# A change to a kernel

A Trainium2 kernel in raw Bass. Each change is traced through the code before it is run; then its result is given, and at the end why.

## The inputs

From the reference program:

~~~python
D_MODEL = 1024
BATCH = 1
SEQ = 512
DEPTH = 1
ATTN_GROUPS = ((128, 1), (512, 4), (2048, 16))
ATTN_HEADS_PER_GROUP = 8
ATTN_HEAD_DIM = 64
ATTN_BLOCK = 128
N_ATTN_HEADS = len(ATTN_GROUPS) * ATTN_HEADS_PER_GROUP
ATTN_QKV_WIDTH = 3 * N_ATTN_HEADS * ATTN_HEAD_DIM
ATTN_OUT = ATTN_HEADS_PER_GROUP * ATTN_HEAD_DIM
GLA_HEADS = 4
GLA_DK = D_MODEL // 2
GLA_DV = D_MODEL
GLA_HK = GLA_DK // GLA_HEADS
GLA_HV = GLA_DV // GLA_HEADS
GLA_GATE_RANK = 16
GLA_TAU = 16.0
GLA_CHUNK = 64
D_FF = 4 * D_MODEL
N_BRANCHES = 2
EPS = 1e-6
_IN_SIZES = (ATTN_QKV_WIDTH, GLA_DK, GLA_DK, GLA_DV, GLA_DV, GLA_GATE_RANK, N_BRANCHES * D_MODEL)
D_IN = sum(_IN_SIZES)
_IN_OFFSETS = tuple(int(v) for v in np.cumsum(_IN_SIZES)[:-1])
DEPTH_2 = 2
HEAD_DIM = 64
A_Q_HEADS = 8
A_KV_HEADS = 2
A_GROUP = A_Q_HEADS // A_KV_HEADS
A_WINDOW = 128
A_BLOCK = 128
B_HEADS = 8
GRID_W = 64
NA_KH = 8
NA_KW = 16
RET_HEADS = 8
RET_DK = D_MODEL // RET_HEADS
RET_DV = 2 * D_MODEL // RET_HEADS
def setup_inputs(seed=0):
    out = dict(first_inputs(seed))
    for name, value in second_inputs(seed + 1).items():
        if name != "x":
            out[name + "_2"] = value
    return out
def setup_inputs(seed=0):
    import zlib
    import numpy as np
    out = dict(_drawn_inputs(seed))
    spreads = {}
    factors = {'norm1_g': 2.944,
     'attn_q_norm_g': 8.0,
     'attn_k_norm_g': 8.0,
     'gla_gate_bias': 3.038,
     'gla_out_norm_g': 6.776,
     'branch_gate_bias': 3.499,
     'norm2_g': 2.709,
     'attn_norm_e_2': 8.0,
     'q_norm_a_2': 8.0,
     'k_norm_a_2': 8.0,
     'sink_a_2': 4.782,
     'q_norm_b_2': 8.0,
     'k_norm_b_2': 8.0,
     'rpb_b_2': 38.458,
     'ret_norm_o_2': 4.055,
     'ret_gn_o_2': 27.605,
     'mlp_norm_2': 2.72}
    for name, (base, spread) in spreads.items():
        noise = np.random.default_rng([zlib.crc32(name.encode()), seed]).standard_normal(out[name].shape)
        drawn = base * np.exp(spread * noise) if base else spread * noise
        out[name] = __import__('jax').numpy.asarray(drawn.astype(out[name].dtype))
    for name, factor in factors.items():
        out[name] = (out[name] * factor).astype(out[name].dtype)
    return out
~~~

## The kernel

This version passes the check below. Parts that the changes do not touch are left out, as marked.

~~~python
from contextlib import ExitStack
import concourse.bass as bass
from concourse import mybir
F32 = mybir.dt.float32
F32R = mybir.dt.float32r
ALU = mybir.AluOpType
ACT = mybir.ActivationFunctionType
AX = mybir.AxisListType
P = 128
SEQ = 512
D = 1024
KD = D // P
NT = SEQ // P
FF = 4 * D
FB = FF // D
EPS = 1e-6
GN_EPS = 1e-5
NEG = -1.0e30
E = 64
QKV = 3 * 24 * E
QG, KG, VG = QKV, QKV + 512, QKV + 1024
RG, PA, GATE = QKV + 2048, QKV + 3072, QKV + 3088
GROUPS = 3
QA, KA, VA, QB, KB, VB = 0, 512, 640, 768, 1280, 1792
HEADS = 8
VEC = {}
# ... lines 27 to 29 left out
VROWS = sum(n for _, n in VEC.values())
HEADVEC = ["attn_q_norm_g", "attn_k_norm_g", "q_norm_a_2", "k_norm_a_2", "q_norm_b_2", "k_norm_b_2"]
VALL = VROWS + len(HEADVEC)
WEIGHTS = ["w_in", "w_attn_branch", "w_gla_branch", "w_out", "w_ff_up", "w_ff_down", "w_in_e_2", "w_out_e_2",
           "w_in_o_2", "w_out_o_2", "w_mlp_in_2", "w_mlp_out_2"]
class Count:
    def __init__(self):
        self.n = 0
        self.loop = 0
    def up(self):
        self.n += 1
        return self.n + self.loop
# ... lines 42 to 47 left out
        for spec, part in todo:
# ... lines 49 to 58 left out
    def ff(i, w1, w2, row):
        steps[f"ff{i}"] = len(units)
        for f in range(FB):
            for j in range(KD):
                units.append(("up", w1, row, f * D + P * j, KD, j))
            for j in range(KD):
                units.append(("down", w2, row * 4 + f * D, P * j, KD, j))
    def beside(specs, parts):
        n = len(specs)
        return [(s, parts[len(parts) * i // n:len(parts) * (i + 1) // n]) for i, s in enumerate(specs)]
    w = "w_in"
    dil = [[("att", "dil", s, k) for k in range(4)] for s in range(32 + ATT["dil"][1])]
    def three(p):
        return ([("head", w, 0, 512 * g + P * p, KD, ("d", "q", p, g)) for g in range(GROUPS)]
                + [("head", w, 0, 1536 + 512 * g + P * p, KD, ("d", "k", p, g)) for g in range(GROUPS)]
                + [("turn", w, 0, 3072 + 512 * g + P * p, KD, ("d", p, g)) for g in range(GROUPS)])
    def gates(branch):
        return [("sigmoid", w, 0, GATE + D * branch + P * j, KD, (branch, j)) for j in range(KD)]
    def gla_head(h):
        return ([("copy", w, 0, QG + P * h, KD, ("gq", h)), ("copy", w, 0, KG + P * h, KD, ("gk", h))]
                + [("turn", w, 0, VG + 2 * P * h + P * i, KD, ("g", h, i)) for i in range(2)]
                + [("silu", w, 0, RG + 2 * P * h + P * i, KD, ("g", h, i)) for i in range(2)])
# ... lines 81 to 99 left out
    def pair(p):
        return [("head", w, 0, QB + P * p, KD, ("b", "q", p)), ("head", w, 0, KB + P * p, KD, ("b", "k", p)),
                ("turn", w, 0, VB + P * p, KD, ("b", p))]
    def w_out_e(half):
        return [("down", "w_out_e_2", 512 * half, P * j, 4, j) for j in range(KD)]
# ... lines 105 to 119 left out
    def head(h):
        w = "w_in_o_2"
        return ([("copy", w, 0, P * h, KD, ("q", h)), ("copy", w, 0, D + P * h, KD, ("k", h))]
                + [("turn", w, 0, 2 * D + 2 * P * h + P * i, KD, (h, i)) for i in range(2)]
                + [("silu", w, 0, 4 * D + 2 * P * h + P * i, KD, (h, i)) for i in range(2)])
# ... lines 125 to 137 left out
ATT = {"win": (2, 3), "near": (2, 3), "dil": (1, 2)}
def build(nc, a, out):
    units, steps = plan()
    weights = {n: a[n].rearrange("a k n -> (a k) n") for n in WEIGHTS}
    with ExitStack() as ctx:
        def sb(name, shape, dt=F32):
            return ctx.enter_context(nc.sbuf_tensor(name, shape, dt))
        def sem(name):
            return ctx.enter_context(nc.semaphore(name))
        x = sb("x", [P, KD, SEQ])
        raw = sb("raw", [P, 4, KD, P])
        whi = sb("whi", [P, 4, KD, P], F32R)
        wlo = sb("wlo", [P, 4, KD, P], F32R)
        hhi = sb("hhi", [P, KD, SEQ], F32R)
        hlo = sb("hlo", [P, KD, SEQ], F32R)
        uhi = sb("uhi", [P, KD, SEQ], F32R)
        ulo = sb("ulo", [P, KD, SEQ], F32R)
# ... lines 155 to 164 left out
        psum = ctx.enter_context(nc.psum_tensor("psum", [P, 8, 512], F32))
        MB = psum[:, 7, :]
        eps = const[:, 0:1]
        def gain(name, k, tiles=0):
            c = VEC[name][0] + k
            return vec[:, c:c + 1]
        raw_in = [sem(f"raw_in{i}") for i in range(4)]
        hi_done, lo_done = sem("hi_done"), sem("lo_done")
        unit_done, evacuated, posted = sem("unit_done"), sem("evacuated"), sem("posted")
# ... lines 174 to 178 left out
        norm_h, norm_hi, norm_lo = sem("norm_h"), sem("norm_hi"), sem("norm_lo")
# ... lines 180 to 185 left out
        NORMS = [("l1", "norm1_g", 0), ("ff0", "norm2_g", 0), ("l2", "attn_norm_e_2", 0), ("ff1", "mlp_norm_2", 0),
                 ("l3", "ret_norm_o_2", 0), ("ff2", "mlp_norm_2", KD)]
        ORDER = {n[0]: i for i, n in enumerate(NORMS)}
        def first(name):
            return steps[name] if name.startswith("ff") else steps[name][0][0]
        shared = [u for u, s in enumerate(units) if s[0] in ("turn", "head")]
        shared_before = {u: shared[i - 1] if i else None for i, u in enumerate(shared)}
        CONSTS = 8
        HALVINGS = (64, 32, 16, 8, 4, 2, 1)
        ARENA = 17000
        UNIT_OF = {s[:4]: u for u, s in enumerate(units)}
        XB = psum[:, 6, :]
        at = [0]
        def place(*shape):
            n = 1
            for d in shape:
                n *= d
            v = arena[:, at[0]:at[0] + n]
            at[0] += n
            assert at[0] <= ARENA, at[0]
            if len(shape) == 2:
                v = v.rearrange("p (a b) -> p a b", a=shape[0])
            return v
# ... lines 209 to 235 left out
        def gla_head_places():
            return place(SEQ), place(SEQ), place(NT, 2 * P), place(2, SEQ)
# ... lines 238 to 280 left out
        def unit_of(*key):
            return UNIT_OF[key]
# ... lines 283 to 328 left out
        GL = 8
        OUT0 = 4
        def out_index(half, i):
            return i if half < 0 else OUT0 + 4 * half + i
        TURNS = {u: i for i, u in enumerate(u for u, s in enumerate(units) if s[0] == "turn")}
        HEADU = {u: i for i, u in enumerate(u for u, s in enumerate(units) if s[0] == "head")}
        GATES = ("silu", "sigmoid")
        GATEU = {u: i for i, u in enumerate(u for u, s in enumerate(units) if s[0] in GATES)}
        block = ctx.enter_context(nc.Block())
        @block.sync
        def _(sp):
# ... lines 340 to 342 left out
            def load(u, row=0, col=0, more=0):
                _, name, row0, col0, kt, _ = units[u]
                if u >= 4:
                    sp.wait_ge(hi_done, u - 3 + more)
                    sp.wait_ge(lo_done, u - 3 + more)
                src = weights[name][bass.ds(row0 + row, kt * P), bass.ds(col0 + col, P)]
                sp.dma_start(raw[:, u % 4, 0:kt, :], src.rearrange("(k p) c -> p k c", p=P)).then_inc(raw_in[u % 4], 16)
            def static(name):
                for u, _, _ in steps[name]:
                    if u is not None and u >= 4:
                        load(u)
            def ff(i):
                with sp.Fori(0, FB) as f:
                    for j in range(16):
                        load(steps[f"ff{i}"] + j, 0 if j < 8 else f * D, f * D if j < 8 else 0, f * 16)
            for u in range(4):
                load(u)
            for name, (r0, n) in VEC.items():
                sp.dma_start(rows[r0:r0 + n, :], a[name].rearrange("a (n p) -> (a n) p", p=P)).then_inc(vec_in, 16)
            for i, name in enumerate(HEADVEC):
                for half in range(2):
                    sp.dma_start(rows[VROWS + i:VROWS + i + 1, 64 * half:64 * half + 64], a[name]).then_inc(vec_in, 16)
# ... lines 365 to 374 left out
        def _(pool):
            count = Count()
            def done(ins):
                ins.then_inc(const_done, 1)
                pool.wait_ge(const_done, count.up())
# ... lines 380 to 391 left out
            done(pool.memset(g_mask[:, :, :], 0.0))
            for i, m in enumerate(HALVINGS[2:]):
                v = g_mask[:, i, :].rearrange("p (b h w) -> p b h w", h=2, w=m)[:, :, 1, :]
                done(pool.memset(v, 1.0))
# ... lines 396 to 401 left out
            for j in range(4):
                r = g_mask[32 * j:32 * j + 32, 5, :]
                done(pool.affine_select(out=r, in_=r, compare_op=ALU.not_equal, fill=1.0, base=0,
                                        pattern=[[-1, 32]], channel_multiplier=1))
            pool.wait_ge(norm_lo, KD)
            done(pool.memset(d_pick, 0.0))
            for i, m in enumerate((4, 16)):
                v = d_pick[0:m, i, :].rearrange("p (a b) -> p a b", b=m)
                done(pool.affine_select(out=v, in_=v, compare_op=ALU.not_equal, fill=1.0, base=0,
# ... lines 411 to 424 left out
            pool.sem_inc(pa_ones, 1)
            pool.wait_ge(norm_lo, KD * (ORDER["l2"] + 1))
            done(pool.memset(select, 0.0))
            for i in range(2):
# ... lines 429 to 439 left out
            for half in range(2):
                pool.wait_ge(near_made, 8 * (half + 1))
                b = near_bias[half].rearrange("p (q c) -> p q c", c=64)
                for i in range(2):
                    r = slice(64 * i, 64 * i + 64)
                    v = b[r, :, 0:48]
                    done(pool.affine_select(out=v, in_=v, compare_op=ALU.is_ge, fill=NEG, base=8,
# ... lines 447 to 450 left out
                pool.sem_inc(near_masked, 1)
            pool.wait_ge(norm_lo, KD * (ORDER["l3"] + 1))
            pool.iota(r_dist, pattern=[[1, 7 * P]], base=-3 * P, channel_multiplier=-1,
                      allow_small_or_imprecise_dtypes=True).then_inc(dist_ready, 1)
        @block.scalar
        def _(act):
            chain = Count()
            def split_hi(u, more=0):
                kt = units[u][4] if u < len(units) else KD
                act.wait_ge(raw_in[u % 4], 16 * (u // 4 + 1) + more * 4)
                if u >= 4:
                    act.wait_ge(unit_done, u - 3 + more)
                nc.scalar.copy(whi[:, u % 4, 0:kt, :], raw[:, u % 4, 0:kt, :]).then_inc(hi_done, 1)
            def evacuate(u, more=0):
                act.wait_ge(unit_done, u + 1 + more)
                if u >= 2:
                    act.wait_ge(posted, u - 1 + more)
                kind, which = units[u][0], units[u][5]
                g, s, t = psum[:, u % 2, :], stage[:, u % 2, :], tmp[:, u % 2, :]
# ... lines 470 to 481 left out
                elif kind == "up":
                    nc.scalar.activation(s, g, ACT.Relu).then_inc(evacuated, 1)
                elif kind == "copy" and which[0] in ("k", "gq"):
                    nc.scalar.activation(s, g, ACT.Copy, scale=float(P) ** -0.5).then_inc(evacuated, 1)
                else:
                    nc.scalar.copy(s, g).then_inc(evacuated, 1)
            def continue_with(u):
                kind, t = units[u][0], tmp[:, u % 2, :]
                if kind == "head":
                    act.wait_ge(head_sum, HEADU[u] + 1)
                    nc.scalar.activation(t, XB, ACT.Ln, bias=eps, scale=1.0 / 64).then_inc(act_step, 1)
                    act.wait_ge(act_step, chain.up())
                    nc.scalar.activation(t, t, ACT.Exp, scale=-0.5).then_inc(head_rstd, 1)
                if kind in GATES:
                    act.wait_ge(evacuated, u + 1)
                    nc.scalar.activation(t, t, ACT.Exp, scale=-1.0).then_inc(act_step, 1)
                    act.wait_ge(act_step, chain.up())
                    nc.scalar.activation(t, t, ACT.Ln, bias=1.0).then_inc(gate_ln, 1)
            def gate(u):
                t = tmp[:, u % 2, :]
                act.wait_ge(gate_log, GATEU[u] + 1)
                nc.scalar.activation(t, t, ACT.Exp, scale=1.0 if units[u][0] == "silu" else -1.0).then_inc(gate_exp, 1)
            def decay(h):
                act.wait_ge(ret_exp, h + 1)
                nc.scalar.activation(r_decay[h % 2], r_exp, ACT.Exp).then_inc(ret_decay, 1)
# ... lines 507 to 521 left out
            def rates():
                act.wait_ge(norm_lo, KD * (ORDER["l3"] + 1))
                for i, rate in enumerate(("decay_fwd_o_2", "decay_bwd_o_2")):
                    act.dma_start(r_lg[:, 8 * i:8 * i + 8], a[rate].partition_broadcast(P)).then_inc(rate_in, 16)
                act.wait_ge(rate_in, 32)
                nc.scalar.activation(r_lt, r_lg, ACT.Abs).then_inc(act_step, 1)
                act.wait_ge(act_step, chain.up())
                nc.scalar.activation(r_lt, r_lt, ACT.Exp, scale=-1.0).then_inc(act_step, 1)
                act.wait_ge(act_step, chain.up())
                nc.scalar.activation(r_lt, r_lt, ACT.Ln, bias=1.0).then_inc(rate_ready, 1)
                decay(0)
            def att(run, s, k=0):
# ... lines 534 to 537 left out
                if 0 <= i < count:
# ... lines 539 to 542 left out
                    for r in range(-(-n // 4)):
                        act.wait_ge(att_t, rounds[g] + r + 1)
                        if r == 0 and g >= len(it["pt"]):
                            act.wait_ge(att_pv, g - len(it["pt"]) + 1)
                        w = P * min(4, n - 4 * r)
# ... lines 548 to 560 left out
            def gate_up_load():
                act.dma_start(g_up[0:16, :], a["gla_gate_up"][0]).then_inc(up_in, 16)
                act.dma_start(g_up[16:17, :], a["gla_gate_bias"]).then_inc(up_in, 16)
            def heads_out(half, i):
                n = max(4 * half, 0) + i
                m = out_index(half, i)
                act.wait_ge(out_pe, m + 1)
                nc.scalar.copy(uhi[:, n, :], psum[:, 2 + n % 2, :]).then_inc(out_hi, 1)
                if half < 0 and i == 3:
                    act.wait_ge(out_lo, 3)
                    act.wait_ge(out_pe, 4)
                    gate_up_load()
            def lg(t):
                l = g_e[t % 2]
                act.wait_ge(lg_pe, t + 1)
                if t >= 2:
                    act.wait_ge(lg_done, t - 1)
                nc.scalar.activation(l, psum[:, 2 + t, :], ACT.Abs).then_inc(act_step, 1)
                act.wait_ge(act_step, chain.up())
                nc.scalar.activation(l, l, ACT.Exp, scale=-1.0).then_inc(act_step, 1)
                act.wait_ge(act_step, chain.up())
                nc.scalar.activation(l, l, ACT.Ln, bias=1.0).then_inc(lg_ln, 1)
# ... lines 583 to 615 left out
            def bias(half, i):
                if i < 0:
                    act.wait_ge(dist_pool, 1)
                    nc.scalar.activation(win_dist, win_dist, ACT.Abs).then_inc(dist_abs, 1)
                    return
                act.wait_ge(near_sums, 8 * half + i + 1)
                o = near_bias[half].rearrange("p (q c) -> p q c", c=64)[:, :, 8 * i:8 * i + 8]
                nc.scalar.copy(o, psum[:, 2 + i % 2, 0:448].rearrange("p (c q) -> p q c", c=8)).then_inc(near_made, 1)
            def nothing(*_):
                pass
            PARTS = {"ret": ret, "att": att, "heads_out": heads_out, "bias": bias, "lg": lg, "gla": gla, "mask": nothing}
            def static(name):
# ... lines 628 to 631 left out
                if name == "l2":
                    act.wait_ge(norm_lo, KD * (ORDER["l2"] + 1))
                    act.dma_start(sinks, a["sink_a_2"].partition_broadcast(P)).then_inc(sink_in, 16)
                    act.dma_start(rpb_rows[0:120, :], a["rpb_b_2"].rearrange("a h j c -> (a h j) c")).then_inc(rpb_in, 16)
                last = first(NORMS[ORDER[name] + 1][0]) - KD
                for u, prev, parts in steps[name]:
# ... lines 638 to 648 left out
                    for part in parts if not soon else []:
                        PARTS[part[0]](*part[1:])
                    if prev is not None and units[prev][0] in GATES:
                        gate(prev)
            def square(n, k):
                if n:
                    act.wait_ge(posted, first(NORMS[n][0]) - KD + k + 1)
                else:
                    act.wait_ge(x_ready, k + 1)
                if k >= 2:
                    act.wait_ge(norm_sum, (KD - 1) * n + k - 1)
                nc.scalar.activation(tmp[:, k % 2, :], x[:, k, :], ACT.Square).then_inc(norm_sq, 1)
            def squares_after(n, k):
                if n < len(NORMS) and k >= 1:
                    square(n, k - 1)
                    if k == KD - 1:
                        square(n, k)
            def norm(n):
                act.wait_ge(norm_total, n + 1)
                nc.scalar.activation(tmp[:, 0, :], MB, ACT.Ln, bias=eps, scale=1.0 / D).then_inc(act_step, 1)
                act.wait_ge(act_step, chain.up())
                nc.scalar.activation(tmp[:, 1, :], tmp[:, 0, :], ACT.Exp, scale=-0.5).then_inc(norm_rstd, 1)
                for k in range(KD):
                    act.wait_ge(norm_h, KD * n + k + 1)
                    nc.scalar.copy(hhi[:, k, :], hn[:, k, :]).then_inc(norm_hi, 1)
            def ff_block(b, more, following=None):
                for j in range(17):
                    if j:
                        evacuate(b + j - 1, more)
                    if j < 16 and not (following == len(NORMS) and j >= 14):
                        split_hi_ff(b, j + 2, more)
                    if following is not None:
                        squares_after(following, j - 9)
            def split_hi_ff(b, j, more):
                u = b + j
                act.wait_ge(raw_in[u % 4], 16 * (u // 4 + 1) + more * 4)
                act.wait_ge(unit_done, u - 3 + more)
                nc.scalar.copy(whi[:, u % 4, :, :], raw[:, u % 4, :, :]).then_inc(hi_done, 1)
            def ff(i):
                b = steps[f"ff{i}"]
                with act.Fori(0, FB - 1) as f:
                    ff_block(b, f * 16)
                ff_block(b, 16 * (FB - 1), ORDER[f"ff{i}"] + 1)
# ... lines 692 to 698 left out
            split_hi(1)
            for n, (name, _, _) in enumerate(NORMS):
                norm(n)
                if name.startswith("ff"):
# ... lines 703 to 709 left out
        def _(dve):
            chain = Count()
            def split_lo(u, more=0, kt=KD):
                dve.wait_ge(hi_done, u + 1 + more)
                dve.tensor_tensor(wlo[:, u % 4, 0:kt, :], raw[:, u % 4, 0:kt, :], whi[:, u % 4, 0:kt, :].bitcast(F32),
                                  ALU.subtract).then_inc(lo_done, 1)
            def gate_logarithm(u):
                s, t = stage[:, u % 2, :], tmp[:, u % 2, :]
                dve.wait_ge(gate_ln, GATEU[u] + 1)
                if units[u][0] == "silu":
                    dve.scalar_tensor_tensor(out=t, in0=s, scalar=0.0, in1=t, op0=ALU.min,
                                             op1=ALU.subtract).then_inc(gate_log, 1)
                else:
                    dve.tensor_tensor(t, s, t, ALU.add).then_inc(gate_log, 1)
            def post(u, more=0):
# ... lines 725 to 727 left out
                if kind == "copy":
                    which, h = j
                    if which == "pa":
                        dve.wait_ge(pa_ones, 1)
                        dve.tensor_copy(g_pa[0:16, :], s[0:16, :]).then_inc(posted, 1)
                    elif which in ("gq", "gk"):
                        dve.tensor_copy(g_head[h % 2][which == "gk"], s).then_inc(posted, 1)
                    else:
                        dve.tensor_copy((r_q if which == "q" else r_k)[h % 2], s).then_inc(posted, 1)
                if kind == "sigmoid":
                    branch, i = j
                    if branch == 0 and i == 0:
                        dve.wait_ge(att_o, run_at["dil"] + 24)
                    dve.wait_ge(gate_exp, GATEU[u] + 1)
                    dve.tensor_copy((mixed if branch == 0 else gate1)[:, i, :], tmp[:, u % 2, :]).then_inc(posted, 1)
                if kind == "branch":
                    branch, i = j
                    if branch == 0:
                        dve.tensor_tensor(mixed[:, i, :], mixed[:, i, :], s, ALU.mult).then_inc(posted, 1)
                    else:
                        t = tmp[:, u % 2, :]
# ... lines 749 to 751 left out
                        dve.wait_ge(dve_step, chain.up())
                        dve.tensor_copy(hhi[:, i, :], t).then_inc(dve_step, 1)
                        dve.wait_ge(dve_step, chain.up())
                        dve.tensor_tensor(hlo[:, i, :], t, hhi[:, i, :].bitcast(F32), ALU.subtract).then_inc(posted, 1)
                if kind == "turn":
                    if j[0] == "a":
# ... lines 758 to 768 left out
                    dve.wait_ge(turned, TURNS[u] + 1)
                    dve.tensor_copy(o, XB.rearrange("p (t c) -> p t c", t=NT)).then_inc(posted, 1)
                if kind == "head":
                    layer, which, i = j[:3]
# ... lines 773 to 785 left out
                    ins = dve.scalar_tensor_tensor(out=o, in0=s, scalar=vec[:, g:g + 1], in1=t, op0=ALU.mult, op1=ALU.mult)
                    if layer == "a" and which == "k":
                        ins.then_inc(dve_step, 1)
                        dve.wait_ge(dve_step, chain.up())
                        dve.tensor_copy(e_k2[0:64, :], e_k[64:128, :]).then_inc(dve_step, 1)
                        dve.wait_ge(dve_step, chain.up())
                        ins = dve.tensor_copy(e_k2[64:128, :], e_k[0:64, :])
                    ins.then_inc(posted, 1)
                if kind == "silu":
                    h, i = j[-2:]
                    dest = g_head[h % 2][3] if j[0] == "g" else r_g[h % 2]
                    dve.wait_ge(gate_exp, GATEU[u] + 1)
                    dve.tensor_tensor(dest[:, i, :], s, tmp[:, u % 2, :], ALU.mult).then_inc(posted, 1)
                if kind in ("down", "mix"):
                    dve.tensor_tensor(x[:, j, :], x[:, j, :], s, ALU.add).then_inc(posted, 1)
                if kind == "up":
                    t = tmp[:, u % 2, :]
                    dve.tensor_tensor(t, s, s, ALU.mult).then_inc(dve_step, 1)
                    dve.wait_ge(dve_step, chain.up())
                    dve.tensor_copy(uhi[:, j, :], t).then_inc(dve_step, 1)
                    dve.wait_ge(dve_step, chain.up())
                    dve.tensor_tensor(ulo[:, j, :], t, uhi[:, j, :].bitcast(F32), ALU.subtract).then_inc(posted, 1)
            def decay(h):
                dve.wait_ge(ret_decay, h) if h else dve.wait_ge(dist_ready, 1)
                dve.tensor_scalar(r_exp, r_dist, r_lt[:, 8 + h:9 + h], None, ALU.mult).then_inc(dve_step, 1)
                dve.wait_ge(dve_step, chain.up())
                dve.scalar_tensor_tensor(out=r_exp, in0=r_dist, scalar=r_lg[:, h:h + 1], in1=r_exp,
                                         op0=ALU.mult, op1=ALU.min).then_inc(ret_exp, 1)
            def rates():
                dve.wait_ge(rate_ready, 1)
                dve.scalar_tensor_tensor(out=r_lg, in0=r_lg, scalar=0.0, in1=r_lt, op0=ALU.min,
                                         op1=ALU.subtract).then_inc(dve_step, 1)
                dve.wait_ge(dve_step, chain.up())
                dve.tensor_scalar(r_lt, r_lg, -1.0, None, ALU.mult).then_inc(dve_step, 1)
                dve.wait_ge(dve_step, chain.up())
                decay(0)
            def ret(h, part):
# ... lines 823 to 834 left out
                if part == 4:
                    dve.wait_ge(ret_rstd, h + 1)
                    dve.wait_ge(posted, UNIT_OF["silu", "w_in_o_2", 0, 4 * D + 2 * P * h + P] + 1)
                    if h == 4:
                        dve.wait_ge(unit_done, UNIT_OF["down", "w_out_o_2", 0, D - P] + 1)
                    for i in range(2):
                        y = r_y[:, i, :]
# ... lines 842 to 846 left out
                        dve.wait_ge(dve_step, chain.up())
                        dve.tensor_copy(uhi[:, j, :], y).then_inc(dve_step, 1)
                        dve.wait_ge(dve_step, chain.up())
                        dve.tensor_tensor(ulo[:, j, :], y, uhi[:, j, :].bitcast(F32), ALU.subtract).then_inc(ret_out, 1)
                if part == 2 and h + 1 < HEADS:
                    decay(h + 1)
            def att(run, s, k=0):
# ... lines 854 to 857 left out
                def softmax():
# ... lines 859 to 861 left out
                    c = cols[:, g % 4, :]
                    if run == "win" and s % NT == 0:
                        h = it["h"]
                        if h == 0:
                            dve.wait_ge(dist_pool, 2)
                        dve.tensor_scalar(win_bias[h % 2], win_dist, -2.0 ** -(h + 1), None, ALU.mult).then_inc(dve_step, 1)
                        dve.wait_ge(dve_step, chain.up())
                    if run == "dil" and s == 0:
                        dve.wait_ge(mask_ready, 1)
                    if run == "near" and s % 16 == 0:
                        dve.wait_ge(near_masked, s // 16 + 1)
                    dve.wait_ge(att_qk, g + 1)
# ... lines 874 to 890 left out
                def normalise():
# ... lines 892 to 903 left out
                    dve.tensor_scalar(it["out"], MB[:, 0:E], c[:, 3:4], None, ALU.mult).then_inc(att_o, 1)
                if run == "dil" and 0 <= i < count:
                    normalise()
                if s < count:
                    softmax()
                if run != "dil" and 0 <= i < count:
                    normalise()
            def heads_out(half, i):
                n = max(4 * half, 0) + i
                dve.wait_ge(out_hi, out_index(half, i) + 1)
                dve.tensor_tensor(ulo[:, n, :], psum[:, 2 + n % 2, :], uhi[:, n, :].bitcast(F32), ALU.subtract).then_inc(out_lo, 1)
            def mask():
                dve.wait_ge(mask_sums, 1)
                dve.memset(d_bias[:, 0:256], 0.0)
                for i in range(2):
                    for c in range(NT):
                        o = 256 + 512 * i + P * c
                        ins = dve.tensor_scalar(d_bias[:, o:o + P], psum[:, 2, P * i:P * i + P], -NEG, NEG, ALU.mult, ALU.add)
                ins.then_inc(mask_copied, 1)
            def lg(t):
                dve.wait_ge(lg_ln, t + 1)
                dve.scalar_tensor_tensor(out=g_lg[:, t, :], in0=psum[:, 2 + t, :], scalar=0.0, in1=g_e[t % 2],
                                         op0=ALU.min, op1=ALU.subtract).then_inc(lg_done, 1)
            def gla(h, part):
# ... lines 928 to 930 left out
                def difference(n):
                    m = HALVINGS[n] if n < 7 else P // 2
                    at_ = m - 1 if n < 7 else P - 1
                    blocks = g_b.rearrange("p (b t) -> p b t", t=2 * m)
                    e = g_e[n % 2].rearrange("p (b t) -> p b t", t=2 * m)
                    if n >= 2:
                        dve.wait_ge(gl_level, GL * h + n - 1)
                    elif h:
                        dve.wait_ge(gl_kt_pe, h)
                    ref = blocks[:, :, at_:at_ + 1].to_broadcast([P, SEQ // (2 * m), 2 * m])
                    dve.tensor_tensor(e, blocks, ref, ALU.subtract).then_inc(gl_d, 1)
                def factors(n):
                    dve.wait_ge(gl_e, k_n + n + 1)
                    e = g_e[n % 2]
                    dve.tensor_tensor(g_qe[n % 2], q, e, ALU.mult)
                    dve.tensor_tensor(e, k, e, ALU.mult).then_inc(gl_f, 1)
# ... lines 947 to 972 left out
                if part == 9:
# ... lines 974 to 990 left out
                    for j in range(4):
                        s_ = slice(32 * j, 32 * j + 32)
                        ins = dve.tensor_copy(g_a[s_, :, s_], g_small[s_, 0, :].rearrange("p (c t) -> p c t", c=NT))
                    ins.then_inc(gl_a, 1)
# ... lines 995 to 1004 left out
                if part == 11:
                    dve.wait_ge(gl_rstd, h + 1)
                    dve.wait_ge(posted, UNIT_OF["silu", "w_in", 0, RG + 2 * P * h + P] + 1)
                    for i in range(2):
                        y = g_head[h % 2][i]
# ... lines 1010 to 1014 left out
                        dve.wait_ge(dve_step, chain.up())
                        dve.tensor_copy(uhi[:, j, :], y).then_inc(dve_step, 1)
                        dve.wait_ge(dve_step, chain.up())
                        dve.tensor_tensor(ulo[:, j, :], y, uhi[:, j, :].bitcast(F32), ALU.subtract).then_inc(gl_out, 1)
            def bias(half, i):
                if i < 0:
                    dve.wait_ge(sink_in, 16)
                    dve.tensor_scalar(sinks_neg, sinks, -1.0, None, ALU.mult).then_inc(dve_step, 1)
                    dve.wait_ge(dve_step, chain.up())
                    dve.wait_ge(rpb_turned, 1)
                    for half in range(2):
                        src = psum[0:31, 5, 0:120].rearrange("p (h j) -> p h j", h=8)[:, :, 1 - half:15 - half]
                        dve.tensor_copy(rpb_cols[32 * half:32 * half + 31, :].rearrange("p (h j) -> p h j", h=8), src)\
                           .then_inc(rpb_ready, 1)
            PARTS = {"ret": ret, "att": att, "heads_out": heads_out, "bias": bias, "lg": lg, "gla": gla, "mask": mask}
            def static(name):
# ... lines 1031 to 1033 left out
                for u, prev, parts in steps[name]:
# ... lines 1035 to 1038 left out
                    if u is not None:
                        split_lo(u + 2, kt=units[u + 2][4])
                    late = prev is not None and units[prev][0] in GATES
                    if late:
                        gate_logarithm(prev)
# ... lines 1044 to 1050 left out
            def add_squares(n, k):
                dve.wait_ge(norm_sq, KD * n + k + 1)
                if k == 0:
                    dve.tensor_copy(squares[:, :], tmp[:, 0, :]).then_inc(norm_sum, 1)
                else:
                    dve.wait_ge(norm_sum, (KD - 1) * n + k)
                    dve.tensor_tensor(squares[:, :], squares[:, :], tmp[:, k % 2, :], ALU.add).then_inc(norm_sum, 1)
            def squares_after(n, k):
                if n < len(NORMS) and k >= 1:
                    add_squares(n, k - 1)
            def norm(n):
                _, name, k0 = NORMS[n]
                dve.wait_ge(norm_rstd, n + 1)
                for k in range(KD + 1):
                    if k < KD:
                        dve.scalar_tensor_tensor(out=hn[:, k, :], in0=x[:, k, :], scalar=gain(name, k0 + k),
                                                 in1=tmp[:, 1, :], op0=ALU.mult, op1=ALU.mult).then_inc(norm_h, 1)
                    if k:
                        dve.wait_ge(norm_hi, KD * n + k)
                        dve.tensor_tensor(hlo[:, k - 1, :], hn[:, k - 1, :], hhi[:, k - 1, :].bitcast(F32),
                                          ALU.subtract).then_inc(norm_lo, 1)
            def ff_block(b, more, following=None):
                for j in range(17):
                    if j < 16 and not (following == len(NORMS) and j >= 14):
                        split_lo(b + j + 2, more)
                    if j:
                        post(b + j - 1, more)
                        if following is not None:
                            squares_after(following, j - 9)
            def ff(i):
                b = steps[f"ff{i}"]
                with dve.Fori(0, FB - 1) as f:
                    chain.loop = f * 16
                    n0 = chain.n
                    ff_block(b, f * 16)
                    assert chain.n == n0 + 16
                chain.n += 16 * (FB - 2)
                chain.loop = 0
                ff_block(b, 16 * (FB - 1), ORDER[f"ff{i}"] + 1)
            dve.wait_ge(const_done, CONSTS)
            for k in range(KD - 1):
                add_squares(0, k)
            dve.wait_ge(x_turned, KD + 1)
            dve.tensor_copy(vec[:, 0:VALL], MB[:, 0:VALL]).then_inc(vec_ready, 1)
            dve.wait_ge(vec_ready, 1)
            b0 = VEC["branch_gate_bias"][0]
            split_lo(0)
            split_lo(1)
            dve.tensor_scalar(nbias[:, :], vec[:, b0:b0 + 16], -1.0, None, ALU.mult).then_inc(vec_ready, 1)
            for n, (name, _, _) in enumerate(NORMS):
                norm(n)
                if name.startswith("ff"):
                    ff(int(name[2]))
                else:
                    static(name)
        @block.tensor
        def _(pe):
            mix0, gla_branch0 = UNIT_OF["mix", "w_out", 0, 0], UNIT_OF["branch", "w_gla_branch", 0, 0]
            norm_before = {first(n[0]): i for i, n in enumerate(NORMS)}
            def products(u, n0, n1, hi, lo, more=0):
                kt = units[u][4]
                g = psum[:, u % 2, :]
                for n in range(n0, n1):
                    k, part = divmod(n, 3)
                    if u in norm_before and part == 0:
                        pe.wait_ge(norm_lo, KD * norm_before[u] + k + 1)
                    if u == mix0 and part == 0:
                        pe.wait_ge(posted, gla_branch0 + k + 1)
                    w, v = ((whi, hi), (whi, lo), (wlo, hi))[part]
                    mm = pe.matmul(g, w[:, u % 4, k, :], v[:, k, :], start=n == 0, stop=n == 3 * kt - 1)
                if n1 == 3 * kt:
                    mm.then_inc(unit_done, 1)
            def begin(u, more=0):
                pe.wait_ge(lo_done, u + 1 + more)
                if u >= 2:
                    pe.wait_ge(evacuated, u - 1 + more)
            def shared_bank(u):
                if u not in shared_before:
                    return
                pe.wait_ge(evacuated, u + 1)
                if shared_before[u] is not None:
                    pe.wait_ge(posted, shared_before[u] + 1)
                if units[u][0] == "turn":
                    for t in range(NT):
                        mm = pe.transpose(XB[:, P * t:P * t + P], stage[:, u % 2, P * t:P * t + P], ident[:, :])
                    mm.then_inc(turned, 1)
                else:
                    pe.matmul(XB, bones[:, :], tmp[:, u % 2, :], start=True, stop=True).then_inc(head_sum, 1)
            def ret(h, part):
                q, k, v = r_q[h % 2], r_k[h % 2], r_v[h % 2]
                if part < 2:
                    for j in (2 * part, 2 * part + 1):
                        if j == 0:
                            pe.wait_ge(posted, UNIT_OF["turn", "w_in_o_2", 0, 2 * D + 2 * P * h + P] + 1)
                        if NT * h + j >= 2:
                            pe.wait_ge(ret_a, NT * h + j - 1)
                        pe.matmul(psum[:, 2 + j % 2, :], k[:, P * j:P * j + P], q, start=True, stop=True).then_inc(ret_qk, 1)
                if part == 2:
                    if h:
                        pe.wait_ge(ret_y, 2 * h)
                    for j in range(NT):
                        pe.wait_ge(ret_a, NT * h + j + 1)
                        for i in range(2):
                            mm = pe.matmul(psum[:, 4 + i, :], v[:, j, P * i:P * i + P], r_a[:, j, :],
                                           start=j == 0, stop=j == NT - 1)
                    mm.then_inc(ret_pv, 1)
                if part in (3, 4):
                    if part == 3:
                        pe.wait_ge(ret_y, 2 * h + 2)
                        if h:
                            pe.wait_ge(ret_rstd, h)
                    else:
                        pe.wait_ge(ret_sq, h + 1)
                    src = r_y if part == 3 else r_sq
                    for i in range(2):
                        mm = pe.matmul(MB, ones[:, :], src[:, i, :], start=i == 0, stop=i == 1)
                    mm.then_inc(ret_mean if part == 3 else ret_var, 1)
            def att(run, s, k=0):
                at, count = run_at[run], run_n[run]
                turn_lag, use_lag = ATT[run]
                def scores():
                    g = at + s
                    it = items[g]
                    pe.wait_ge(posted, it["unit"] + 1)
                    back = 3 if run != "dil" else 1
                    if s == 0:
# ... lines 1177 to 1187 left out
                def use(g):
                    it = items[g]
                    pt = it["pt"][g % len(it["pt"])]
                    pe.wait_ge(att_copy, rounds[g + 1])
                    if g:
                        pe.wait_ge(att_o, g)
                    n = len(it["values"])
                    for b in range(n):
                        mm = pe.matmul(MB[:, 0:E], pt[:, P * b:P * b + P], it["values"][b], start=b == 0, stop=b == n - 1)
                    mm.then_inc(att_pv, 1)
                def turn(g, only=None):
# ... lines 1199 to 1202 left out
                    for r in range(-(-n // 4)):
                        if only is not None and r != only:
                            continue
                        if rounds[g] + r:
# ... lines 1207 to 1210 left out
                if run == "dil":
                    if k == 0 and 0 <= s - use_lag < count:
                        use(at + s - use_lag)
                    if k == 0 and s < count:
                        scores()
                    if k and 0 <= s - turn_lag < count:
                        turn(at + s - turn_lag, k - 1)
                    return
# ... lines 1219 to 1239 left out
            def mask():
                pe.wait_ge(pick_ready, 1)
                for i, m in enumerate((4, 16)):
                    mm = pe.matmul(psum[:, 2, P * i:P * i + P], d_pick[0:m, i, :], d_pick[0:m, i, :], start=True, stop=True)
                mm.then_inc(mask_sums, 1)
            def lg(t):
                if t == 0:
                    pe.wait_ge(up_in, 32)
                    pe.wait_ge(posted, UNIT_OF["copy", "w_in", 0, PA] + 1)
                    pe.wait_ge(out_lo, 4)
                pe.matmul(psum[:, 2 + t, :], g_pa[0:17, P * t:P * t + P], g_up[0:17, :], start=True, stop=True).then_inc(lg_pe, 1)
            def gla(h, part):
# ... lines 1252 to 1277 left out
                if part == 0:
                    pe.wait_ge(posted, UNIT_OF["turn", "w_in", 0, VG + 2 * P * h + P] + 1)
                    if h == 0:
                        pe.wait_ge(lg_done, NT)
# ... lines 1282 to 1320 left out
            def bias(half, i):
# ... lines 1322 to 1332 left out
                for c in range(8):
                    z = 63 - (8 * i + c)
                    for low in range(2):
                        r = slice(32 * low, 32 * low + 31)
                        mm = pe.matmul(psum[64 * low:64 * low + 64, 2 + i % 2, 56 * c:56 * c + 56], select[r, z:z + 64],
                                       rpb_cols[r, 56 * half:56 * half + 56], start=True, stop=True)
                mm.then_inc(near_sums, 1)
            PARTS = {"ret": ret, "att": att, "heads_out": heads_out, "bias": bias, "lg": lg, "gla": gla, "mask": mask,
                     "shared_bank": shared_bank}
            def operands_ready(u):
                names = units[u][:4]
                if names == ("branch", "w_attn_branch", 0, 0):
                    pe.wait_ge(out_lo, 4)
                if names == ("branch", "w_gla_branch", 0, 0):
                    pe.wait_ge(gl_out, 8)
                if names == ("down", "w_out_e_2", 0, 0):
                    pe.wait_ge(out_lo, OUT0 + 4)
                if names == ("down", "w_out_e_2", 512, 0):
                    pe.wait_ge(out_lo, OUT0 + 8)
                if names == ("down", "w_out_o_2", 0, 0):
                    pe.wait_ge(ret_out, 8)
                if names == ("down", "w_out_o_2", D, 0):
                    pe.wait_ge(ret_out, 12)
                if names == ("down", "w_out_o_2", D + 4 * P, 0):
                    pe.wait_ge(ret_out, 16)
            def static(name):
                for u, prev, parts in steps[name]:
                    if u is not None:
                        begin(u)
                        total = 3 * units[u][4]
                        k0 = units[u][2] % D // P
                        operand = (uhi[:, k0:, :], ulo[:, k0:, :]) if units[u][0] in ("down", "branch") else (hhi, hlo)
                        operands_ready(u)
                    soon = any(part[0] == "gla" for part in parts)
                    between = [("shared_bank", prev)] * (prev is not None)
                    between = parts + between if soon else between + parts
                    n = len(between) + 1
                    for i, part in enumerate(between):
                        if u is not None:
                            products(u, total * i // n, total * (i + 1) // n, *operand)
                        PARTS[part[0]](*part[1:])
                    if u is not None:
                        products(u, total * (n - 1) // n, total, *operand)
            def norm(n):
                pe.wait_ge(norm_sum, (KD - 1) * (n + 1))
                pe.matmul(MB, ones[:, :], squares[:, :], start=True, stop=False)
                pe.wait_ge(norm_sq, KD * (n + 1))
                pe.matmul(MB, ones[:, :], tmp[:, (KD - 1) % 2, :], start=False, stop=True).then_inc(norm_total, 1)
            def ff(i):
                b = steps[f"ff{i}"]
                with pe.Fori(0, FB) as f:
                    for j in range(16):
                        u = b + j
                        begin(u, f * 16)
                        for k in range(KD):
                            if j == 8:
                                pe.wait_ge(posted, b + k + 1 + f * 16)
                            products(u, 3 * k, 3 * k + 3, *((hhi, hlo) if j < 8 else (uhi, ulo)))
            pe.wait_ge(const_done, CONSTS)
            for k in range(KD):
                if k % 4 == 0:
                    pe.wait_ge(x_in[k // 4], 16)
                if k >= 2:
                    pe.wait_ge(x_ready, k - 1)
                for t in range(NT):
                    mm = pe.transpose(psum[:, k % 2, P * t:P * t + P], xin[:, t, P * k:P * k + P], ident[:, :])
                mm.then_inc(x_turned, 1)
            pe.wait_ge(vec_in, 16 * (len(VEC) + 2 * len(HEADVEC)))
            pe.transpose(MB[:, 0:VALL], rows[0:VALL, :], ident[0:VALL, 0:VALL]).then_inc(x_turned, 1)
            pe.wait_ge(x_ready, KD)
            pe.wait_ge(vec_ready, 1)
            for n, (name, _, _) in enumerate(NORMS):
                norm(n)
                if name.startswith("ff"):
                    ff(int(name[2]))
                else:
                    static(name)
            pe.wait_ge(posted, len(units))
            for n in range(2 * NT):
                if n >= 2:
                    pe.wait_ge(out_copied, n - 1)
                for k in range(4):
                    mm = pe.transpose(psum[:, n % 2, P * k:P * k + P],
                                      x[:, 4 * (n % 2) + k, P * (n // 2):P * (n // 2) + P], ident[:, :])
                mm.then_inc(out_turned, 1)
def kernel(**inputs):
    import numpy as _np
    import concourse.bacc as _bacc
    from concourse.bass_utils import run_bass_kernel_spmd as _run
    nc = _bacc.Bacc("TRN2", target_bir_lowering=False, num_devices=1)
    arrays, args = {}, {}
    for name, value in inputs.items():
        v = _np.ascontiguousarray(value)
        arrays[f"in_{name}_dram"] = v
        args[name] = nc.dram_tensor(f"in_{name}_dram", v.shape, mybir.dt.from_np(v.dtype), kind="ExternalInput").ap()
    out = nc.dram_tensor("out_0_dram", (1, SEQ, D), F32, kind="ExternalOutput").ap()
    build(nc, args, out)
    r = _run(nc, [arrays], core_ids=[0])
    return r.results[0]["out_0_dram"]
~~~

## The check

Each version is built for the chip and then run in the instruction-level simulator with its race detector on. The run must end, and the outputs must be finite and agree with the reference within bounds. A version can fail by a data race, a semaphore race, a deadlock, NaN or inf, wrong values, a read of memory that it has not written, or a refusal by the build. The simulator fills memory that was never written with NaN and refuses most reads of bytes that still belong to an earlier tile. The race detector takes semaphore waits and drains, with what follows from them, as order. Queue order serves between TensorE's matmuls and transposes, except in the row-tile case below; on another engine it does not order a compute instruction's write after an earlier compute instruction's read, whatever the distance. It also counts as data races, when nothing orders them, two engines on one PSUM bank and 32-partition quadrant, reads included; two matmuls from different row tiles of one tiling mode into one bank and quadrant; and two Pool instructions in which different Q7 cores both read or both write the same 16 partitions, the cores being counted from each operand's start partition. A wait on an engine's compute instruction covers its earlier compute instructions. Most reads of SBUF or PSUM bytes last written under another tensor's name are refused, padding included.

## Change 1, to the kernel above

~~~diff
--- before.py
+++ after.py
@@ -1120,6 +1120,14 @@
                     mm = pe.matmul(g, w[:, u % 4, k, :], v[:, k, :], start=n == 0, stop=n == 3 * kt - 1)
                 if n1 == 3 * kt:
                     mm.then_inc(unit_done, 1)
+            def half_products(u, k, half, hi, lo):
+                c = slice(256 * half, 256 * half + 256)
+                g = psum[:, u % 2, c]
+                for part, (w, v) in enumerate(((whi, hi), (whi, lo), (wlo, hi))):
+                    mm = pe.matmul(g, w[:, u % 4, k, :], v[:, k, c], start=k == 0 and part == 0,
+                                   stop=k == KD - 1 and part == 2)
+                if k == KD - 1 and half == 1:
+                    mm.then_inc(unit_done, 1)
             def begin(u, more=0):
                 pe.wait_ge(lo_done, u + 1 + more)
                 if u >= 2:
@@ -1384,10 +1392,11 @@
                     for j in range(16):
                         u = b + j
                         begin(u, f * 16)
-                        for k in range(KD):
-                            if j == 8:
-                                pe.wait_ge(posted, b + k + 1 + f * 16)
-                            products(u, 3 * k, 3 * k + 3, *((hhi, hlo) if j < 8 else (uhi, ulo)))
+                        for half in range(2):
+                            for k in range(KD):
+                                if j == 8 and half == 0:
+                                    pe.wait_ge(posted, b + k + 1 + f * 16)
+                                half_products(u, k, half, *((hhi, hlo) if j < 8 else (uhi, ulo)))
             pe.wait_ge(const_done, CONSTS)
             for k in range(KD):
                 if k % 4 == 0:
~~~

### Trace

1. Hunk one adds `half_products(u, k, half, hi, lo)` to the tensor block. It writes `psum[:, u % 2, c]` with `c` = 0:256 or 256:512, so bank 0 or 1. It reads `whi`/`wlo[:, u % 4, k, :]` and `hi`/`lo[:, k, c]`, and increments `unit_done` at k = 7, half = 1, part = 2. Hunk two replaces `for k in range(KD)` in `ff` with two passes over k. It keeps the `posted` wait for j == 8, half == 0, and drops the calls to `products`.

2. Shapes: is each new operand legal? The stationary operand is `w[:, u % 4, k, :]`, [128, 128] F32R, and the moving one is [128, 256] F32R. The output is [128, 256] F32, 1 KiB inside one 2 KiB bank, starting at byte 0 or 1024. Both operands come from SBUF and the output is in PSUM. `kt` is KD for both "up" and "down" units of `ff`, so `k == KD - 1` matches the unit's last k. `enumerate(((whi, hi), (whi, lo), (wlo, hi)))` gives the same three pairs as before. Legal and complete.

3. Accumulation: does the second `start` damage the first half? For u with u % 2 = 0, half 0 issues 24 matmuls on columns 0:256. The first (k=0, part=0) has start and the last (k=7, part=2) has stop. Then half 1 begins with start on columns 256:512 of the same bank. The Trainium skill's PSUM page says a first matmul clears the written bits over the whole 2 KiB bank on the quadrants touched, but not the data. Half 0 receives no further matmul, so its sums stay as they are. At half 1, k=0 part=1, the bits of columns 256:512 are set again and it adds. The middle trip k=4 adds in both halves. The two groups are never open together, so this suspicion closes on the loop order, `half` outside `k`.

4. Completion count: `unit_done` rises once per unit, at half 1, k = 7. Over 16 units and FB = 4 trips that is 64, as before. The increment sits on the last of 48 matmuls, and a wait on it covers the earlier ones. `evacuate` waits `unit_done >= u + 1 + more`, so both halves are finished when ScalarE reads the bank. `begin` still waits `evacuated >= u - 1 + more` before the bank is reused. Closed.

5. The `posted` wait: for j == 8, half 0 waits `b + k + 1 + f * 16` for k = 0..7, so after k = 7 all eight `uhi`/`ulo` blocks of this trip are posted. Half 1 follows on the same queue and needs no new wait. For j = 9..15 the same holds. Does `uhi` get overwritten too early in the next trip? Trip f+1, j=0 post needs unit b+16(f+1) evacuated, which needs its `unit_done`, which PE raises after all of trip f. Closed.

6. What goes with the removed `products` call? Its body holds
`if u in norm_before and part == 0:`
`    pe.wait_ge(norm_lo, KD * norm_before[u] + k + 1)`.
`norm_before = {first(n[0]): i for i, n in enumerate(NORMS)}`, and `first` returns `steps[name]` for names that begin with "ff". So `norm_before` has keys `steps["ff0"]` with i = 1, `steps["ff1"]` with i = 3 and `steps["ff2"]` with i = 5. In `ff(0)`, j = 0 gives u = b = `steps["ff0"]`; the old code waited `norm_lo >= 9` for k = 0, up to `norm_lo >= 16` for k = 7. `half_products` has no such wait. The mix0 wait in the same body concerns a static unit only, and static still uses `products`.

7. Can another wait stand in for it? On PE, `norm(1)` waits `norm_sum >= 14` and `norm_sq >= 16`, then issues the MB matmul that increments `norm_total`. Next comes `ff(0)`: `begin(b, 0)` waits `lo_done >= b + 1` and `evacuated >= b - 1`. DVE's static loop runs `split_lo(u + 2, ...)` for every unit up to b - 1, so `lo_done` reaches b + 2 in the static part, ahead of DVE's `norm(1)`. `evacuated >= b - 1` means unit b - 2 is evacuated. The squares of norm 1 wait on `posted` up to b, which needs every unit through b - 1 posted, so that value too is reached before `norm_total`. Neither wait implies anything about the new `hhi` or `hlo`.

8. The writers: ScalarE in `norm(n)` waits `norm_total >= 2`, does Ln and Exp, and then, on `norm_h >= 9`, writes `nc.scalar.copy(hhi[:, 0, :], hn[:, 0, :])`. VectorE writes `hlo[:, k - 1, :]` after `norm_hi`. Both follow the very matmul that increments `norm_total`. PE goes straight on to `half_products(b, 0, 0, hhi, hlo)` and reads `hhi[:, 0, 0:256]` and `hlo[:, 0, 0:256]`. No semaphore lies between that read and the ScalarE or VectorE write, in either direction. k = 7 is in the same state, and so is half 1.

9. How far does it reach? Unit b + 1 needs `lo_done >= b + 2`, also reached before the norm, so it is exposed too. Unit b + 2 needs `lo_done >= b + 3`, which DVE's `ff_block` posts after its `norm`, so from there the order returns. The values would also suffer: PE can read the previous contents of `hhi`/`hlo`, which are finite, in the first up unit of ff0. That is a later symptom of the same missing order. No deadlock arises, since only a wait was lost.

10. The same gap recurs at `ff1` and `ff2`. Static layers keep their waits through `products`, so the first report belongs to `ff0`.

11. Weighing: the bank split, counts and `posted` waits hold. The lost `norm_lo` waits leave TensorE reads of `hhi`/`hlo` unordered with the ScalarE and VectorE writes of norm 1, on every schedule, since no chain of waits joins them. Wrong finite values would follow from stale reads but are seen only by comparing outputs. The forecast is a data race on `hhi` or `hlo` in SBUF at the start of `ff0`.

Verdict before the run: it fails with a data race (chance of passing: 3 in 100).

### Result

The version failed with a data race.

~~~text
RaceCondition: Single-core race (core 0)
WRITE(hhi) without proper synchronization with prior op READ(hhi) which is PE instruction #3562, but this WRITE is only synchronized with PE instructions through #3559.
Prior Instruction I-13540 :  PE Matmult out=[dt.float32@psum_set+512:[[4096, 128], [1, 256]]] in=[dt.float32r@hhi_set:[[4096, 128], [1, 256]], dt.float32r@wlo_set+1024:[[4096, 128], [1, 128]]] start_tensor_calc=False stop_tensor_calc=False tile_size=(128, 128) tile_position=(0, 0) 
Current Instruction I-2864 : ACT TensorCopy wait:S[norm_h]>=9 out=[dt.float32r@hhi_set:[[4096, 128], [1, 512]]] in=[dt.float32@arena_set:[[17000, 128], [1, 512]]]  update:S[norm_hi]++1
~~~

## Trying a fix

Steps 6 to 8 found this fault. PE #3562 reads `hhi` and `wlo` at k = 0, half 0, into bank 1; the ACT write waits only `norm_h` >= 9 and is ordered through #3559. The lost `norm_lo` wait must return before half 0's reads.

~~~diff
--- before.py
+++ after.py
@@ -1395,4 +1395,6 @@
                         for half in range(2):
                             for k in range(KD):
+                                if j == 0 and half == 0:
+                                    pe.wait_ge(norm_lo, KD * norm_before[u] + k + 1)
                                 if j == 8 and half == 0:
                                     pe.wait_ge(posted, b + k + 1 + f * 16)
~~~

For `ff0`, `ff1` and `ff2` the first unit again waits for each k block, and `norm_lo` follows `norm_hi`, so both operands are ready. Half 1 and later units follow in the PE queue. The norm needs only the earlier `norm_total`, so no deadlock cycle arises, and later trips find the count met. The remaining risk is the second `start` in a bank whose first half is finished; it clears bits and leaves the sums. Chance of passing: 93 in 100.

The patched version passed the check.

The pass confirms that the restored `norm_lo` wait orders the `hhi` and `hlo` accesses, and that the two-half accumulation keeps the values; the patched version was not run on a chip. The patch cures the fault. It gives up no part of the change: the first unit may still run beside the norm, but it reads each k block only after that block's `norm_lo` increment. The same wait could stand in `half_products`, keyed on `norm_before` and `half == 0`.

## Why change 1 failed

The deciding rule is the check's: a write and a read of the same bytes by two engines need an order that follows from semaphore waits or drains, whichever of the two comes first. Before the change, the `norm_lo` wait inside `products` supplied it for the first unit of each `ff`. A chip would be exposed too: the Trainium skill's architecture overview calls unsynchronized concurrent access to one memory a real hazard. Here the matmuls could consume the earlier `hhi` and `hlo`.

The trace in hindsight. The forecast of the trace was right. Step 6 decided it by listing the wait that left with `products`; steps 7 and 8 showed that nothing else supplies the order. Step 7 rests partly on DVE's `static`, some of whose lines are left out, though its `split_lo(u + 2, ...)` call is printed. The message confirms the `hhi` race at one norm; an `hlo` race and the recurrence at `ff1` and `ff2` were not reported. The patched version keeps the two-half accumulation, which bears out step 3 in the simulator. The stale values of step 9 were not observed.

To carry over. When a loop is moved from a shared helper to a new one, list every wait inside the old helper's body, and check for each whether the new path still meets it, or another chain of waits supplies the same order, before the access that it guards.
